# A change to a kernel

A Trainium2 kernel in raw Bass. Each change is traced through the code before it is run; then its result is given, and at the end why.

## The inputs

From the reference program:

~~~python
D_MODEL = 1024
BATCH = 1
SEQ = 256
DEPTH = 4
N_MIXERS = 3
N_MEM = 256
GRID_W = 64
HEAD_DIM = 64
ROPE_THETA = 10000.0
LN_EPS = 1e-5
RMS_EPS = 1e-6
MASK_VALUE = -1e30
FNET_GROUPS = 4
GQA_Q_HEADS = D_MODEL // HEAD_DIM
GQA_KV_HEADS = GQA_Q_HEADS // 4
Q_BLOCK = 128
DIL_PAIRS = ((128, 1), (512, 4), (2048, 16))
DIL_GROUPS = len(DIL_PAIRS)
DIL_HEADS = D_MODEL // HEAD_DIM
DIL_WIDTH = DIL_GROUPS * DIL_HEADS * HEAD_DIM
MEM_HEADS = 4
MEM_WIDTH = MEM_HEADS * HEAD_DIM
BRANCH_WIDTH = D_MODEL
INNER = BRANCH_WIDTH + MEM_WIDTH
TAIL = INNER + MEM_WIDTH
COLS_A = TAIL
COLS_B = GQA_Q_HEADS * HEAD_DIM + 2 * GQA_KV_HEADS * HEAD_DIM + TAIL
COLS_C = 3 * DIL_WIDTH + TAIL
N_LAYERS_A = (DEPTH + 2) // 3
N_LAYERS_B = (DEPTH + 1) // 3
N_LAYERS_C = DEPTH // 3
DEEPNORM_ALPHA = (2.0 * DEPTH) ** 0.25
DEEPNORM_BETA = (8.0 * DEPTH) ** -0.25
DEPTH_2 = 2
CHUNK = 128
D_MIX = D_MODEL
GMLP_HEADS = 4
GMLP_HEAD_DIM = 64
GMLP_W = GMLP_HEADS * GMLP_HEAD_DIM
SSD_HEADS = 6
def setup_inputs(seed=0):
    out = dict(first_inputs(seed))
    for name, value in second_inputs(seed + 1).items():
        if name != "x":
            out[name + "_2"] = value
    return out
def setup_inputs(seed=0):
    import zlib
    import numpy as np
    out = dict(_drawn_inputs(seed))
    spreads = {}
    factors = {'mem': 2.999,
     'w_mem_kv': 2.778,
     'q_norm_g': 8.0,
     'k_norm_g': 8.0,
     'gmlp_v_norm_g_2': 21.351,
     'gmlp_b_s_2': 8.0,
     'ssd_conv_b_2': 2.865,
     'ssd_norm_g_2': 4.023,
     'mla_q_norm_g_2': 8.0,
     'mla_kv_norm_g_2': 8.0,
     'final_norm_g_2': 22.465,
     'norm_mlp_g_2': 2.864}
    for name, (base, spread) in spreads.items():
        noise = np.random.default_rng([zlib.crc32(name.encode()), seed]).standard_normal(out[name].shape)
        drawn = base * np.exp(spread * noise) if base else spread * noise
        out[name] = __import__('jax').numpy.asarray(drawn.astype(out[name].dtype))
    for name, factor in factors.items():
        out[name] = (out[name] * factor).astype(out[name].dtype)
    return out
~~~

## The kernel

This version passes the check below. Parts that the changes do not touch are left out, as marked.

~~~python
from contextlib import ExitStack
import numpy as np
import concourse.bass as bass
from concourse import mybir
F32 = mybir.dt.float32
F32R = mybir.dt.float32r
I32 = mybir.dt.int32
ACT = mybir.ActivationFunctionType
ALU = mybir.AluOpType
AX = mybir.AxisListType
P = 128
S = 256
NB = S // P
D = 1024
KT = D // P
# ... lines 16 to 18 left out
BIG = 3.0e38
# ... lines 20 to 25 left out
PROBS = 4
# ... lines 27 to 29 left out
GW = D // 4
DIL_W = 3 * D
# ... lines 32 to 46 left out
HALF = GW // 2 + 1
RAW_SLOTS = 3
SPLIT_SLOTS = 3
# ... lines 50 to 101 left out
def build(nc, A, out):
    _, n_kept = constants()
    with ExitStack() as ctx:
# ... lines 105 to 109 left out
        h_hi = sb("h_hi", [P, KT, S], F32R)
        h_lo = sb("h_lo", [P, KT, S], F32R)
# ... lines 112 to 114 left out
        dft_hi = sb("dft_hi", [P, 2, 2 * HALF], F32R)
        dft_lo = sb("dft_lo", [P, 2, 2 * HALF], F32R)
# ... lines 117 to 121 left out
        N_COL_A, N_COL_B = 80, 106
        col_a = sb("col_a", [P, N_COL_A])
        col_b = sb("col_b", [P, N_COL_B])
# ... lines 125 to 128 left out
        split_t = sb("split_t", [P, 2, 512])
# ... lines 130 to 132 left out
        bank = [ctx.enter_context(nc.psum_tensor(f"bank{i}", [P, 512], F32)) for i in range(8)]
# ... lines 134 to 136 left out
        ident = K("ident")
        class Steps:
            def __init__(self, name):
                self.sem = ctx.enter_context(nc.semaphore(name))
                self.order, self.made, self.unit = {}, 0, {}
                every.append(self)
            def at(self, key):
                return self.order.setdefault(key, len(self.order) + 1)
            def after(self, key):
                return self.sem, self.at(key)
            def next(self, key):
                self.made += 1
                assert self.at(key) == self.made, (key, self.at(key), self.made)
                self.unit[key] = len(units) - 1
                return 1
        every = []
        product_done = Steps("product_done")
# ... lines 154 to 159 stand in the diff
        w_rounded = Steps("w_rounded")
        w_split = Steps("w_split")
        tables_rounded = Steps("tables_rounded")
        tables_split = Steps("tables_split")
        a_exp = Steps("a_exp")
        row_stats = Steps("row_stats")
# ... lines 166 to 168 left out
        rows_normal = Steps("rows_normal")
        rows_normal_v = Steps("rows_normal_v")
        h_rounded = Steps("h_rounded")
        h_ready = Steps("h_ready")
# ... lines 173 to 181 left out
        rope_read = Steps("rope_read")
        values_read = Steps("values_read")
        tokens_read = Steps("tokens_read")
        spectrum_read = Steps("spectrum_read")
# ... lines 186 to 216 left out
        unit_done = {}
        open_unit = {}
        down_done = {}
        left = {}
# ... lines 221 to 233 left out
        rows_b = arena[0:N_COL_B, 7428:7428 + P]
# ... lines 235 to 275 left out
        def S_(at, n):
            return stat[:, at:at + n]
# ... lines 278 to 282 left out
        def ln_cols(i):
            if i == 0:
                return col_a[:, 0:8], col_a[:, 8:16]
            return col_a[:, 16 + 8 * (i - 1):24 + 8 * (i - 1)], col_a[:, 48 + 8 * (i - 1):56 + 8 * (i - 1)]
        col_at, n_b = {}, 0
# ... lines 288 to 300 left out
        def rows_of(w, k0, kts, c0, n):
            return w[k0:k0 + kts * P, c0:c0 + n].rearrange("(k p) n -> p k n", p=P), kts, n
        LAYERS = [("a", 0), ("b", 0), ("c", 0), ("a", 1)]
        LAYER_NAMES = [f"{k}{j}" for k, j in LAYERS] + [("d0", "mix")]
        BY_SCALAR = [(0, 0), (0, 1), (1, 1)]
        C_SECTIONS = [("qk", 0), ("v", 0), ("qk", 1), ("gates",), ("qk", 2), ("v", 1), ("qk", 3)]
        C_EARLY_GATES = (4, 0, 1, "qm")
        C_PAIRS = [("d", 0, b) for b in range(NB)] + [("d", 1, b) for b in range(NB)] + [("d", 2, b) for b in range(NB)] + [("d", 3, b) for b in range(NB)]
# ... lines 309 to 316 left out
        C_BANK = {}
# ... lines 318 to 329 left out
        def attention_order(n, lags=LONG, steps="stv"):
            lag = dict(zip("stv", (0, *lags)))
            for i in range(n + lags[-1]):
# ... lines 333 to 338 stand in the diff
        B_CHUNK_BANK = ((2, 3), (0, 2), (0, 1))
        def b_out_key(L, q):
            if q % 2 == 0:
# ... lines 342 to 346 left out
        def _(pe):
            def unit(source):
                u = len(units)
                units.append(source)
                pe.wait_ge(w_split.sem, w_split.at(u))
                slot, (_, kts, n) = u % SPLIT_SLOTS, source
                return u, [w[:, slot, 0:kts * n].rearrange("p (k n) -> p k n", k=kts) for w in (w_hi, w_lo)]
            def mm3(o, lhs, rhs, start, stop):
                nc.tensor.matmul(o, lhs[0], rhs[0], start=start, stop=False)
                nc.tensor.matmul(o, lhs[0], rhs[1], start=False, stop=False)
                return nc.tensor.matmul(o, lhs[1], rhs[0], start=False, stop=stop)
            def hT(k, b=None):
                cols = slice(0, S) if b is None else slice(b * P, (b + 1) * P)
                return h_hi[:, k, cols], h_lo[:, k, cols]
            def rT(k, b=None):
                cols = slice(0, S) if b is None else slice(b * P, (b + 1) * P)
# ... lines 363 to 375 left out
            def feature_major(key, b, source, act, reader=act_read, hidden=None):
# ... lines 377 to 383 left out
                step = kts if hidden is None else 2
# ... lines 385 to 393 left out
            def token_major(keys, banks, sources, act, reader=act_read, hidden=None, opened=True, closed=True):
# ... lines 395 to 400 left out
                for s, source in enumerate(sources):
                    u, w = unit(source)
                    _, kts, n = source
                    step = kts if hidden is None else 2
                    for k2, b in [(k2, b) for k2 in range(0, kts, step) for b in range(NB)]:
# ... lines 406 to 413 left out
                        if last_unit and closed:
                            i.then_inc(product_done.sem, product_done.next(keys[b]))
                        elif b == NB - 1:
                            i.then_inc(product_done.sem, product_done.next(("unit", u)))
# ... lines 418 to 427 left out
            def hidden_from_rows(L, b0):
                for b in range(NB):
                    for j in range(4):
                        if b == 0:
                            pe.wait_ge(rows_normal.sem, rows_normal.at((L, 0, j // 2)))
                            if b0 + j in left:
                                pe.wait_ge(*left[b0 + j])
                            left[b0 + j] = tiles_read.after((L, "zt", j))
                        elif j < 2:
                            pe.wait_ge(rows_normal_v.sem, rows_normal_v.at(L))
                        else:
                            pe.wait_ge(rows_normal.sem, rows_normal.at((L, 1, 1)))
                        for m in range(2):
                            k = 2 * j + m
# ... lines 442 to 447 stand in the diff
                        pe.wait_ge(*left[4 + j])
                    left[4 + j] = tiles_read.after((L, "zt", j))
                    for b in range(NB):
                        pe.wait_ge(dve_read.sem, dve_read.at((*added, n, b)))
                        for m in range(2):
                            k = 2 * j + m
                            i = nc.tensor.transpose(bank[4 + j][:, m * S + b * P:m * S + (b + 1) * P], x[:, b, k * P:(k + 1) * P], ident)
                    i.then_inc(product_done.sem, product_done.next((L, "zt", j)))
# ... lines 456 to 466 left out
            def out_unit(L, i, n, k0, kts, bs=range(NB)):
# ... lines 468 to 470 left out
                for b in bs:
# ... lines 472 to 477 left out
                    elif b == NB - 1:
                        m.then_inc(product_done.sem, product_done.next(("unit", u)))
# ... lines 480 to 487 left out
            nc.tensor.transpose(bank[0][:, 0:N_COL_A], rows_a, ident[0:N_COL_A, 0:N_COL_A])\
                .then_inc(product_done.sem, product_done.next(("cols", "a")))
# ... lines 490 to 496 left out
            left[5] = act_read.after(("mem", "v"))
            o = bank[5]
            for b in range(NB):
                for k in range(KT):
                    i = mm3(o[:, b * MEM_W:(b + 1) * MEM_W], rT(k, b), [a[:, k, :] for a in w], k == 0, k == KT - 1)
            i.then_inc(product_done.sem, product_done.next(("mem", "v")))
            unit_done[u] = ("mem", "v")
            for li, (kind, j) in enumerate(LAYERS):
# ... lines 505 to 514 stand in the diff
                    def spectrum():
# ... lines 516 to 532 stand in the diff
                        pe.wait_ge(dve_read.sem, dve_read.at((L, "f1", t, 1)))
                        n_b = A_SPECTRUM_BANK[t]
                        if n_b in left:
                            pe.wait_ge(*left[n_b])
                        left[n_b] = out_read.after((L, "f2", t))
                        o = bank[n_b]
# ... lines 539 to 603 left out
                    out_unit(L, li, 1, 8, 2)
                    out_unit(L, li, 1, 0, 4)
                    out_unit(L, li, 0, 4, 4)
                    out_unit(L, li, 1, 4, 4)
                elif kind == "b":
                    w = A["w_in_b"][0]
# ... lines 610 to 630 stand in the diff
                            for b in range(NB):
                                pe.wait_ge(roped.sem, roped.at((L, "q", t0 // 2, b)))
                            transposes((L, "qt", t), B_TURN_BANK[t % 2],
                                       [qkv[:, b, m * P:(m + 1) * P] for m in (2 * t, 2 * t + 1) for b in range(NB)], act_read)
# ... lines 635 to 685 left out
                            pair_turned(q - 2)
                        if q < len(B_PAIRS):
                            pair_scores(q)
# ... lines 689 to 697 stand in the diff
                    turn_k()
                    heads(1)
                    half_chunk(1, 1)
# ... lines 701 to 728 left out
                    out_unit(L, li, 1, 8, 2, (0,))
                    residual(L, 1, (1,))
                    out_unit(L, li, 1, 8, 2, (1,))
                    out_unit(L, li, 1, 0, 4)
                    out_unit(L, li, 0, 4, 4)
# ... lines 734 to 759 stand in the diff
                        banks = [C_BANK["v", vh, g, b] for b in range(NB)]
                        u, (hi, lo) = unit(rows_of(w, kh * 512, 4, 2 * DIL_W + g * D + vh * 512, 512))
                        for b in range(NB):
                            if kh == 0:
                                if banks[b] in left:
                                    pe.wait_ge(*left[banks[b]])
                                left[banks[b]] = values_read.after((L, "v", vh, g, b))
# ... lines 767 to 770 left out
                            elif b == 1:
                                m.then_inc(product_done.sem, product_done.next(("unit", u)))
# ... lines 773 to 805 left out
                    def pair_turned(q):
                        for par in range(2):
                            pe.wait_ge(probs_scaled.sem, probs_scaled.at((L, q, par)))
                            pr = c_slot(q, par)
                            cols = [b * S + k * P for k in range(2) for b in range(NB)] if C_PAIRS[q][0] == "m" else [k * P for k in range(4)]
# ... lines 811 to 902 left out
                    out_unit(L, li, 1, 8, 2, (0,))
                    out_unit(L, li, 1, 0, 4, (0,))
                    pair_values(q + 3)
                    residual(L, 1, (1,))
                    out_unit(L, li, 1, 8, 2, (1,))
# ... lines 908 to 914 stand in the diff
                for b in range(NB):
                    n_b = 2 * b + n
                    if j % 2 == 0:
                        if n_b in left:
                            pe.wait_ge(*left[n_b])
                        left[n_b] = act_read.after(("x", b, n))
# ... lines 921 to 947 left out
                            i.then_inc(product_done.sem, product_done.next(("unit", u)))
# ... lines 949 to 1116 left out
                            i.then_inc(product_done.sem, product_done.next(("unit", u)))
# ... lines 1118 to 1251 left out
        def _(act):
            def round_unit(u):
                _, kts, n = units[u]
                act.wait_ge(w_loaded[u % RAW_SLOTS], 16 * sum(len(units[n][0].shape) - 2 for n in range(u % RAW_SLOTS, u + 1, RAW_SLOTS)))
                if u >= SPLIT_SLOTS:
                    act.wait_ge(product_done.sem, product_done.at(unit_done[u - SPLIT_SLOTS]))
                nc.scalar.activation(w_hi[:, u % SPLIT_SLOTS, 0:kts * n], w_raw[:, u % RAW_SLOTS, 0:kts * n], ACT.Copy).then_inc(w_rounded.sem, w_rounded.next(u))
# ... lines 1259 to 1261 left out
            def evac(key, dst, src, func=ACT.Copy, scale=1.0, bias=0.0, ahead=SPLIT_SLOTS):
                round_weights(key, ahead)
                act.wait_ge(product_done.sem, product_done.at(key))
                args = {} if func == ACT.Copy else {"bias": bias}
                nc.scalar.activation(dst, src, func, scale=scale, **args).then_inc(act_read.sem, act_read.next(key))
            def flat2(a):
                return a.rearrange("p a b -> p (a b)")
            def hidden_hi(L, nxt, tiles, tiles_there):
                for j in range(4):
# ... lines 1271 to 1276 stand in the diff
                nc.scalar.activation(flat2(r_hi[:, 2 * j:2 * j + 2, :]), bank[4 + j][:, :], ACT.Copy).then_inc(split_hi.sem, split_hi.next(("mem", j)))
            round_unit(1)
            evac(("cols", "a"), col_a[:], bank[0][:, 0:N_COL_A])
            act.wait_ge(x_loaded, 256)
            for b, n in BY_SCALAR:
                act.wait_ge(row_stats.sem, row_stats.at(("in", b)))
                nc.scalar.activation(z[:, b, n * 512:(n + 1) * 512], x_in[:, b, n * 512:(n + 1) * 512], ACT.Identity,
                                     scale=S_(8 + b, 1), bias=S_(10 + b, 1)).then_inc(rows_normal.sem, rows_normal.next(("in", b, n)))
            hidden_hi("in", "a0", split_t, tiles_read)
            act.wait_ge(ident_loaded, 16)
            act.wait_ge(consts_loaded, 32)
            nc.scalar.activation(flat2(dft_hi[:, :, :]), const_once, ACT.Copy)
            nc.scalar.activation(ident_r[:], ident, ACT.Copy).then_inc(tables_rounded.sem, tables_rounded.next(0))
            evac(("mem", "k"), flat2(mkT[:, :, :]), bank[4][:, :])
            evac(("mem", "v"), flat2(mv[:, :, :]), bank[5][:, :])
# ... lines 1292 to 1304 stand in the diff
                        round_weights((L, "s", q, 1), SPLIT_SLOTS - 1)
                        for par in range(2):
                            act.wait_ge(product_done.sem, product_done.at((L, "s", q, par)))
                            act.wait_ge(row_max.sem, row_max.at((L, q, par)))
                            for b in range(NB):
                                n = 4 * (q % 3) + 2 * par + b
                                ins = nc.scalar.activation(b_slot(q, par)[:, b * S:(b + 1) * S], bank[4 + par][:, b * S:(b + 1) * S], ACT.Exp,
                                                           bias=S_(256 + n, 1), accum_out=S_(268 + n, 1))
# ... lines 1313 to 1336 left out
                elif kind == "b":
# ... lines 1338 to 1350 left out
                    def heads(q):
# ... lines 1352 to 1357 left out
                        if q < len(B_PAIRS):
                            round_weights((L, "s", q, 1), SPLIT_SLOTS - 1)
                            for par in range(2):
# ... lines 1361 to 1364 left out
                                for b in range(NB):
                                    n = 4 * (q % 3) + 2 * par + b
                                    ins = nc.scalar.activation(b_slot(q, par)[:, b * S:(b + 1) * S], bank[4 + par][:, b * S:(b + 1) * S], ACT.Exp,
                                                               bias=S_(256 + n, 1), accum_out=S_(268 + n, 1))
# ... lines 1369 to 1405 left out
                else:
                    def pair_exp(q):
                        kind, _, _ = C_PAIRS[q]
                        round_weights((L, "s", q, 1), 0)
                        for par in range(2):
# ... lines 1411 to 1421 left out
                            else:
                                act.wait_ge(dve_read.sem, dve_read.at((L, "s", q, par)))
                                nc.scalar.activation(pr, pr, ACT.Exp, scale=-1.0,
                                                     bias=S_(16 + 4 * sl, 1), accum_out=S_(32 + 4 * sl, 1)).then_inc(exp_done.sem, exp_done.next((L, q, par)))
# ... lines 1426 to 1465 left out
                    def v_section(vh, turned, before):
                        for i in range(6):
                            heads("v", vh, i, turned=(turned, 2) if i == before else None)
                            if i % 2:
                                if (vh, i) == (1, 1):
                                    act.wait_ge(product_done.sem, product_done.at((L, "ao", 1)))
                                for b in range(NB):
# ... lines 1473 to 1475 left out
                                    nc.scalar.activation(cv[:, b, i // 2, :], bank[C_BANK["v", vh, i // 2, b]][:, :], ACT.Copy).then_inc(values_read.sem, values_read.next(key))
# ... lines 1477 to 1480 left out
                    for n, u in enumerate(C_EARLY_GATES):
                        heads("gates", n, turned=(1, 2) if n == 1 else None)
                        if u == "qm":
                            round_weights((L, "qm"), 1)
                            act.wait_ge(product_done.sem, product_done.at((L, "qm")))
                            nc.scalar.activation(flat2(c_qmT), bank[C_BANK["gates", n, 0]][:, :], ACT.Copy, scale=0.125).then_inc(gate_read.sem, gate_read.next((L, "qm")))
# ... lines 1487 to 1503 left out
                        if q == C_TAIL + 1:
                            gate_raw(3, 2)
                    pair_turned(C_TAIL + 3)
# ... lines 1507 to 1519 stand in the diff
                if square_sum.made:
                    act.wait_ge(square_sum.sem, square_sum.made)
                nc.scalar.activation(squares, a, ACT.Square, accum_out=total).then_inc(square_sum.sem, square_sum.next(key))
            def half_squares(L, key, b, n):
                cols = slice(n * 512, (n + 1) * 512)
                row_squares(z[:, b, cols], x[:, b, cols], S_(2 * b + n, 1), (L, key, b, n))
            for l in range(2):
# ... lines 1527 to 1536 left out
                else:
# ... lines 1538 to 1540 left out
                    for n in range(2):
                        for b in range(NB):
                            act.wait_ge(dve_read.sem, dve_read.at(("d0", "dn", n, b)))
# ... lines 1544 to 1549 left out
                def pair_exp(p):
                    for h in (2 * p, 2 * p + 1):
# ... lines 1552 to 1554 left out
                        for b, (c0, c1) in enumerate(((0, P), (P, P + S))):
# ... lines 1556 to 1559 left out
                            nc.scalar.activation(prob[:, h % PROBS, c0:c1], masked[:, h % 2, c0:c1], ACT.Exp, scale=-1.0,
                                                        bias=S_(16 + 4 * (h % PROBS) + b, 1), accum_out=S_(32 + 4 * (h % PROBS) + b, 1)).then_inc(exp_done.sem, exp_done.next((L, h, b)))
# ... lines 1562 to 1635 left out
                act.wait_ge(product_done.sem, product_done.at((L, "at")))
                nc.scalar.activation(flat2(r_hi[:, 0:2, :]), bank[GATING_BANK][:, :], ACT.Copy).then_inc(split_hi.sem, split_hi.next((L, "at")))
# ... lines 1638 to 1675 left out
        def _(dve):
# ... lines 1677 to 1684 left out
            def product(key, ahead=SPLIT_SLOTS - 1):
                weights(key, ahead)
                dve.wait_ge(product_done.sem, product_done.at(key))
# ... lines 1688 to 1696 left out
            MUL, ADD, SUB = ALU.mult, ALU.add, ALU.subtract
# ... lines 1698 to 1709 left out
            def split_hidden(L, nxt, b0, gain, shift, natural=False, js=range(4), next_gain=None):
                tiles = split_t if next_gain is None else masked
                for j in range(js[0], js[-1] + 2):
                    if j in js:
                        product((L, "zt", j))
                        if j >= 2:
                            dve.wait_ge(h_ready.sem, h_ready.at((nxt, j - 2)))
                        if next_gain is not None and j >= 2:
                            product(("xt", 0) if j == 2 else ("x", 1, 0))
                        t = split_t[:, j % 2, :]
                        for m in range(2):
                            k = 2 * j + m
                            src, dst = bank[b0 + j][:, m * S:(m + 1) * S], t[:, m * S:(m + 1) * S]
                            if natural:
                                src = src.rearrange("p (a b c) -> p a b c", a=4, b=4)
                                dst = dst.rearrange("p (c b a) -> p a b c", a=4, b=4)
                            if shift is None:
                                ins = v.tensor_scalar(dst, src, gain[:, k:k + 1], None, MUL)
                            else:
                                ins = v.tensor_scalar(dst, src, gain[:, k:k + 1], shift[:, k:k + 1], MUL, ADD)
                        ins.then_inc(tiles_read.sem, tiles_read.next((L, "zt", j)))
                        if next_gain is not None:
                            dve.wait_ge(tiles_read.sem, tiles_read.made)
                            for m in range(2):
                                half = slice(m * S, (m + 1) * S)
                                ins = v.tensor_scalar(masked[:, j % 2, half], t[:, half], next_gain[:, 2 * j + m:2 * j + m + 1], None, MUL)
                            ins.then_inc(tiles_gained.sem, tiles_gained.next((L, "zt", j)))
                    if j - 1 in js:
                        pair = slice(2 * j - 2, 2 * j)
                        there = tiles_read if next_gain is None else tiles_gained
                        dve.wait_ge(there.sem, there.at((L, "zt", j - 1)))
                        dve.wait_ge(h_rounded.sem, h_rounded.at((nxt, j - 1)))
# ... lines 1742 to 1747 stand in the diff
                    stt(t, y, a, y, MUL, MUL)
                    if three < 768.0:
                        stt(y, t, three, y, SUB, MUL)
                return v.scalar_tensor_tensor(y, t, three, y, SUB, MUL)
            def row_norm(L, b, factor=1.0):
# ... lines 1753 to 1756 left out
                v.scalar_tensor_tensor(S_(10 + b, 1), mean, -1.0, S_(8 + b, 1), MUL, MUL).then_inc(row_stats.sem, row_stats.next((L, b)))
            def normal_half(L, src):
                v.tensor_scalar(z[:, 1, 0:512], src, S_(154, 1), S_(9, 1), SUB, MUL).then_inc(rows_normal_v.sem, rows_normal_v.next(L))
            def gated(L, j, key, src, parts=range(3), ahead=SPLIT_SLOTS - 1):
                t, pair = split_t[:, 0, :], slice(2 * j, 2 * j + 2)
                for part in parts:
                    if part == 0:
                        product(key, ahead)
                        v.scalar_tensor_tensor(t, src, 1.0 / ALPHA, flat2(gate[:, pair, :]), MUL, MUL).then_inc(out_read.sem, out_read.next(key))
                    elif part == 1:
                        dve.wait_ge(out_read.sem, out_read.at(key))
                        v.tensor_copy(flat2(r_hi[:, pair, :]), t).then_inc(gated_hi.sem, gated_hi.next((L, j)))
                    else:
                        dve.wait_ge(gated_hi.sem, gated_hi.at((L, j)))
                        v.tensor_tensor(flat2(r_lo[:, pair, :]), t, flat2(r_hi[:, pair, :]).bitcast(F32), SUB).then_inc(r_ready.sem, r_ready.next((L, j)))
                        dve.wait_ge(r_ready.sem, r_ready.made)
# ... lines 1773 to 1788 left out
            dve.wait_ge(act_read.sem, act_read.at(("cols", "a")))
            split_hidden("in", "a0", 0, *ln_cols(0))
# ... lines 1791 to 1793 left out
            v.tensor_tensor(flat2(dft_lo[:, :, :]), const_once, flat2(dft_hi[:, :, :]).bitcast(F32), SUB).then_inc(tables_split.sem, tables_split.next("lo"))
            for li, (kind, j) in enumerate(LAYERS):
                L = f"{kind}{j}"
# ... lines 1797 to 1803 stand in the diff
                        for par in range(2):
                            product((L, "s", q, par), 1)
                            v.tensor_reduce(S_(256 + 4 * q + 2 * par, 2), bank[4 + par][:, :].rearrange("p (b k) -> p b k", b=NB), AX.X, ALU.max, negate=True)\
# ... lines 1807 to 1816 left out
                    for of in (4, 0, 1, 2, 3):
                        key, n_b = ((L, "mo"), B_OUT_BANK) if of == 4 else ((L, "f2", of), A_SPECTRUM_BANK[of])
# ... lines 1819 to 2004 left out
                for n in range(2):
                    for b in range(NB):
                        product((L, "wo", n, b))
# ... lines 2008 to 2017 stand in the diff
                product(key)
                xx = x[:, b, n * 512:(n + 1) * 512]
                ins = v.tensor_tensor(xx, xx, o[:, :], ADD) if factor is None else v.scalar_tensor_tensor(xx, o[:, :], factor, xx, MUL, ADD)
                ins.then_inc(dve_read.sem, dve_read.next(key))
# ... lines 2022 to 2028 left out
            for l in range(2):
# ... lines 2030 to 2032 left out
                def latent(i, nm, a, c0, n):
# ... lines 2034 to 2039 left out
                    dve.wait_ge(latent_normal.sem, latent_normal.made)
                val, low, dt = S_(256, 12), S_(76, 12), S_(452, 12)
                def step_inputs():
# ... lines 2043 to 2046 left out
                    dve.wait_ge(steps_in.sem, steps_in.made)
# ... lines 2048 to 2339 left out
~~~

## The check

Each version is built for the chip and then run in the instruction-level simulator with its race detector on. The run must end, and the outputs must be finite and agree with the reference within bounds. A version can fail by a data race, a semaphore race, a deadlock, NaN or inf, wrong values, a read of memory that it has not written, or a refusal by the build. The simulator fills memory that was never written with NaN and refuses most reads of bytes that still belong to an earlier tile.

## Change 1, to the kernel above

~~~diff
--- before.py
+++ after.py
@@ -154,6 +154,7 @@
         act_read = Steps("act_read")
         dve_read = Steps("dve_read")
         tiles_read = Steps("tiles_read")
+        tiles_scaled = Steps("tiles_scaled")
         state_read = Steps("state_read")
         gating_read = Steps("gating_read")
         out_read = Steps("out_read")
@@ -333,6 +334,8 @@
                 for what in steps:
                     if 0 <= i - lag[what] < n:
                         yield what, i - lag[what]
+        def f1_bank(j, g, b):
+            return 2 * (g % 3) + b if j == 0 else g
         A_GATE_BANK, A_SPECTRUM_BANK = (2, 5, 1, 2, 7), (0, 4, 6, 7)
         B_PAIRS = [("m", p) for p in range(2)] + [("h", p) for p in range(8)]
         B_OUT_BANK, B_TURN_BANK = 7, (3, 6)
@@ -442,6 +445,41 @@
                             i = nc.tensor.transpose(bank[b0 + j][:, m * S + b * P:m * S + (b + 1) * P], z[:, b, k * P:(k + 1) * P], ident)
                         if b == NB - 1:
                             i.then_inc(product_done.sem, product_done.next((L, "zt", j)))
+            def turn_rows(L, b):
+                for j in range(4):
+                    n_b = 4 + j
+                    if b == 1 and j < 2:
+                        pe.wait_ge(rows_normal_v.sem, rows_normal_v.at(L))
+                    else:
+                        pe.wait_ge(rows_normal.sem, rows_normal.at((L, b, j // 2)))
+                    if n_b in left:
+                        pe.wait_ge(*left[n_b])
+                    left[n_b] = (tiles_scaled if b == 0 else tiles_read).after((L, "zt", b, j))
+                    for k in (2 * j, 2 * j + 1):
+                        i = nc.tensor.transpose(bank[n_b][:, k % 2 * P:(k % 2 + 1) * P], z[:, b, k * P:(k + 1) * P], ident)
+                    i.then_inc(product_done.sem, product_done.next((L, "zt", b, j)))
+            def chunk_by_halves(before, L, keys, banks, sources, reader):
+                opened = []
+                for b in range(NB):
+                    if banks[b] in left:
+                        pe.wait_ge(*left[banks[b]])
+                    left[banks[b]] = reader.after(keys[b])
+                    for kh in range(2):
+                        if b == 0:
+                            opened.append(unit(sources[kh]))
+                        u, (hi, lo) = opened[kh]
+                        for k in range(4):
+                            if k % 2 == 0:
+                                pe.wait_ge(h_ready.sem, h_ready.at((L, b, 2 * kh + k // 2)))
+                            m = mm3(bank[banks[b]][:, :], hT(4 * kh + k, b), (hi[:, k, :], lo[:, k, :]), kh + k == 0, kh == 1 and k == 3)
+                        if kh == 1:
+                            m.then_inc(product_done.sem, product_done.next(keys[b]))
+                            unit_done[u] = keys[b]
+                        elif b == 1:
+                            m.then_inc(product_done.sem, product_done.next(("unit", u)))
+                            unit_done[u] = ("unit", u)
+                        else:
+                            turn_rows(before, 1)
             def stream_tiles(L, added, n):
                 for j in (2 * n, 2 * n + 1):
                     if 4 + j in left:
@@ -505,10 +543,10 @@
                 L = f"{kind}{j}"
                 if li == 1:
                     pe.wait_ge(rows_b_loaded, 16 * ROW_B_DMAS)
-                    if 3 in left:
-                        pe.wait_ge(*left[3])
-                    left[3] = act_read.after(("cols", "b"))
-                    nc.tensor.transpose(bank[3][:, 0:N_COL_B], rows_b, ident[0:N_COL_B, 0:N_COL_B])\
+                    if 2 in left:
+                        pe.wait_ge(*left[2])
+                    left[2] = act_read.after(("cols", "b"))
+                    nc.tensor.transpose(bank[2][:, 0:N_COL_B], rows_b, ident[0:N_COL_B, 0:N_COL_B])\
                         .then_inc(product_done.sem, product_done.next(("cols", "b")))
                 if kind == "a":
                     w = A["w_in_a"][j]
@@ -516,17 +554,18 @@
                         if j == 0:
                             pe.wait_ge(consts_loaded, 32)
                             pe.wait_ge(tables_split.sem, tables_split.at("lo"))
-                        for g in range(4):
-                            for b in range(NB):
-                                n_b = 2 * (g % 3) + b
-                                if n_b in left:
-                                    pe.wait_ge(*left[n_b])
-                                left[n_b] = (spectrum_read if b == 0 else dve_read).after((L, "f1", g, b))
-                                if j == 1 and b == 0:
-                                    pe.wait_ge(h_ready.sem, h_ready.at((L, g)))
-                                for k in range(2):
-                                    i = mm3(bank[n_b][:, 0:2 * HALF], hT(2 * g + k, b), (dft_hi[:, k, :], dft_lo[:, k, :]), k == 0, k == 1)
-                                i.then_inc(product_done.sem, product_done.next((L, "f1", g, b)))
+                        for g, b in [(g, b) for g in range(4) for b in range(NB)] if j == 0 else [(g, b) for b in range(NB) for g in range(4)]:
+                            n_b = f1_bank(j, g, b)
+                            if n_b in left:
+                                pe.wait_ge(*left[n_b])
+                            left[n_b] = (spectrum_read if b == 0 else dve_read).after((L, "f1", g, b))
+                            if j == 1:
+                                pe.wait_ge(h_ready.sem, h_ready.at((L, b, g)))
+                            for k in range(2):
+                                i = mm3(bank[n_b][:, 0:2 * HALF], hT(2 * g + k, b), (dft_hi[:, k, :], dft_lo[:, k, :]), k == 0, k == 1)
+                            i.then_inc(product_done.sem, product_done.next((L, "f1", g, b)))
+                            if (j, b, g) == (1, 0, 1):
+                                turn_rows(LAYER_NAMES[li - 1], 1)
                     def tokens(t):
                         dt = K("dft_tok").rearrange("p (b s c) -> p b s c", b=NB, s=3)
                         pe.wait_ge(spectrum_read.sem, spectrum_read.at((L, "f1", t, 0)))
@@ -610,21 +649,17 @@
                     def half_chunk(c, kh):
                         banks = B_CHUNK_BANK[c]
                         u, (hi, lo) = unit(rows_of(w, kh * 512, 4, c * 512, 512))
-                        step = 2 if c == 2 else 4
-                        for k2 in range(0, 4, step):
-                            if c == 2:
-                                pe.wait_ge(h_ready.sem, h_ready.at((L, 2 * kh + k2 // 2)))
-                            for b in range(NB):
-                                if kh + k2 == 0:
-                                    if banks[b] in left:
-                                        pe.wait_ge(*left[banks[b]])
-                                    left[banks[b]] = tokens_read.after((L, "p", c, b))
-                                for k in range(k2, k2 + step):
-                                    m = mm3(bank[banks[b]][:, :], hT(4 * kh + k, b), (hi[:, k, :], lo[:, k, :]), kh + k == 0, kh == 1 and k == 3)
-                                if kh == 1 and k2 + step == 4:
-                                    m.then_inc(product_done.sem, product_done.next((L, "p", c, b)))
-                                elif k2 + step == 4 and b == 1:
-                                    m.then_inc(product_done.sem, product_done.next(("unit", u)))
+                        for b in range(NB):
+                            if kh == 0:
+                                if banks[b] in left:
+                                    pe.wait_ge(*left[banks[b]])
+                                left[banks[b]] = tokens_read.after((L, "p", c, b))
+                            for k in range(4):
+                                m = mm3(bank[banks[b]][:, :], hT(4 * kh + k, b), (hi[:, k, :], lo[:, k, :]), kh + k == 0, kh == 1 and k == 3)
+                            if kh == 1:
+                                m.then_inc(product_done.sem, product_done.next((L, "p", c, b)))
+                            elif b == 1:
+                                m.then_inc(product_done.sem, product_done.next(("unit", u)))
                         unit_done[u] = (L, "p", c, 1) if kh == 1 else ("unit", u)
                     def turn_q(t0):
                         for t in (t0, t0 + 1):
@@ -689,9 +724,10 @@
                     def gate(u, b, halves=range(2)):
                         for half in halves:
                             feature_half((L, "gate", u), b, rows_of(w, 0, KT, 1536 + u * 256, 256), half, gate_read)
-                    for c in (2, 0):
-                        for kh in range(2):
-                            half_chunk(c, kh)
+                    chunk_by_halves(LAYER_NAMES[li - 1], L, [(L, "p", 2, b) for b in range(NB)], B_CHUNK_BANK[2],
+                                    [rows_of(w, kh * 512, 4, 1024, 512) for kh in range(2)], tokens_read)
+                    for kh in range(2):
+                        half_chunk(0, kh)
                     feature_major((L, "qm"), 1, rows_of(w, 0, KT, 1536 + INNER, MEM_W), hT)
                     heads(0)
                     half_chunk(1, 0)
@@ -734,26 +770,29 @@
                     out_unit(L, li, 1, 4, 4)
                 else:
                     w = A["w_in_c"][0]
+                    def qk_source(c, g, kh):
+                        at = g * D + c * 256
+                        return w[kh * 512:(kh + 1) * 512, 0:2 * DIL_W].rearrange("(k p) (s n) -> p k s n", p=P, s=2)[:, :, :, at:at + 256], 4, 512
                     def half_chunk(c, i):
                         g, kh = i // 2, i % 2
                         banks = [C_BANK["qk", c, g, b] for b in range(NB)]
-                        at = g * D + c * 256
-                        u, (hi, lo) = unit((w[kh * 512:(kh + 1) * 512, 0:2 * DIL_W].rearrange("(k p) (s n) -> p k s n", p=P, s=2)[:, :, :, at:at + 256], 4, 512))
-                        step = 2 if (c, g) == (0, 0) else 4
-                        for k2 in range(0, 4, step):
-                            if step == 2:
-                                pe.wait_ge(h_ready.sem, h_ready.at((L, 2 * kh + k2 // 2)))
-                            for b in range(NB):
-                                if kh + k2 == 0:
-                                    if banks[b] in left:
-                                        pe.wait_ge(*left[banks[b]])
-                                    left[banks[b]] = rope_read.after((L, "p", c, g, b))
-                                for k in range(k2, k2 + step):
-                                    m = mm3(bank[banks[b]][:, :], hT(4 * kh + k, b), (hi[:, k, :], lo[:, k, :]), kh + k == 0, kh == 1 and k == 3)
-                                if kh == 1 and k2 + step == 4:
-                                    m.then_inc(product_done.sem, product_done.next((L, "p", c, g, b)))
-                                elif k2 + step == 4 and b == 1:
-                                    m.then_inc(product_done.sem, product_done.next(("unit", u)))
+                        if (c, g) == (0, 0):
+                            if kh == 0:
+                                chunk_by_halves(LAYER_NAMES[li - 1], L, [(L, "p", c, g, b) for b in range(NB)], banks,
+                                                [qk_source(c, g, k) for k in range(2)], rope_read)
+                            return
+                        u, (hi, lo) = unit(qk_source(c, g, kh))
+                        for b in range(NB):
+                            if kh == 0:
+                                if banks[b] in left:
+                                    pe.wait_ge(*left[banks[b]])
+                                left[banks[b]] = rope_read.after((L, "p", c, g, b))
+                            for k in range(4):
+                                m = mm3(bank[banks[b]][:, :], hT(4 * kh + k, b), (hi[:, k, :], lo[:, k, :]), kh + k == 0, kh == 1 and k == 3)
+                            if kh == 1:
+                                m.then_inc(product_done.sem, product_done.next((L, "p", c, g, b)))
+                            elif b == 1:
+                                m.then_inc(product_done.sem, product_done.next(("unit", u)))
                         unit_done[u] = (L, "p", c, g, 1) if kh == 1 else ("unit", u)
                     def half_values(vh, i):
                         g, kh = i // 2, i % 2
@@ -908,7 +947,13 @@
                     out_unit(L, li, 1, 0, 4, (1,))
                     out_unit(L, li, 0, 4, 4)
                     out_unit(L, li, 1, 4, 4)
-                hidden_from_rows(L, 4)
+                if li < len(LAYERS) - 1:
+                    for b in range(NB):
+                        for j in range(4):
+                            h_ready.at((LAYER_NAMES[li + 1], b, j))
+                    turn_rows(L, 0)
+                else:
+                    hidden_from_rows(L, 4)
             for j in range(4):
                 pe.wait_ge(tiles_read.sem, tiles_read.at((L, "zt", j)))
                 n = j // 2
@@ -1271,6 +1316,30 @@
                     act.wait_ge(tiles_there.sem, tiles_there.at((L, "zt", j)))
                     nc.scalar.activation(flat2(h_hi[:, 2 * j:2 * j + 2, :]), tiles[:, j % 2, :], ACT.Copy)\
                         .then_inc(h_rounded.sem, h_rounded.next((nxt, j)))
+            def tile_slot(j):
+                return split_t[:, j // 2, j % 2 * 256:j % 2 * 256 + 256].rearrange("p (m s) -> p m s", m=2)
+            def half_hi(nxt, b, j, there):
+                act.wait_ge(there.sem, there.made if there is tiles_scaled else there.at((L, "zt", b, j)))
+                nc.scalar.activation(h_hi[:, 2 * j:2 * j + 2, b * P:(b + 1) * P], tile_slot(j), ACT.Copy).then_inc(h_rounded.sem, h_rounded.next((nxt, b, j)))
+            def normal_rows(L, b, n):
+                act.wait_ge(row_stats.sem, row_stats.at((L, b)))
+                nc.scalar.activation(z[:, b, n * 512:(n + 1) * 512], bank[2 * n + b][:, :], ACT.Identity,
+                                     scale=S_(8 + b, 1), bias=S_(10 + b, 1)).then_inc(rows_normal.sem, rows_normal.next((L, b, n)))
+            def hidden_halves_hi(L, nxt, gain, shift):
+                normal_rows(L, 0, 0)
+                normal_rows(L, 0, 1)
+                for j in range(4):
+                    if j == 2:
+                        normal_rows(L, 1, 1)
+                    act.wait_ge(product_done.sem, product_done.at((L, "zt", 0, j)))
+                    for m in range(2):
+                        k = 2 * j + m
+                        ins = nc.scalar.activation(tile_slot(j)[:, m, :], bank[4 + j][:, m * P:(m + 1) * P], ACT.Identity,
+                                                   scale=gain[:, k:k + 1], bias=shift[:, k:k + 1])
+                    ins.then_inc(tiles_scaled.sem, tiles_scaled.next((L, "zt", 0, j)))
+                    half_hi(nxt, 0, j, tiles_scaled)
+                for j in range(4):
+                    half_hi(nxt, 1, j, tiles_read)
             round_unit(0)
             for j in range(4):
                 act.wait_ge(product_done.sem, product_done.at(("mem", "t", j)))
@@ -1292,13 +1361,13 @@
             for li, (kind, j) in enumerate(LAYERS):
                 L = f"{kind}{j}"
                 if li == 1:
-                    evac(("cols", "b"), col_b[:], bank[3][:, 0:N_COL_B])
+                    evac(("cols", "b"), col_b[:], bank[2][:, 0:N_COL_B])
                 if kind == "a":
                     def spectrum():
                         for g in range(4):
                             round_weights((L, "f1", g, 0), 1)
                             act.wait_ge(product_done.sem, product_done.at((L, "f1", g, 0)))
-                            o = bank[2 * (g % 3)][:, 0:2 * HALF].rearrange("p (s k) -> p s k", s=2)
+                            o = bank[f1_bank(j, g, 0)][:, 0:2 * HALF].rearrange("p (s k) -> p s k", s=2)
                             nc.scalar.activation(spectra[:, 0, g, 0, :, :], o[:, :, 0:P], ACT.Copy)
                             nc.scalar.activation(spectra[:, 0, g, 1, :, :], o[:, :, P:0:-1], ACT.Copy).then_inc(spectrum_read.sem, spectrum_read.next((L, "f1", g, 0)))
                     def pair_exp(q):
@@ -1507,13 +1576,11 @@
                     act.wait_ge(gate_read.sem, gate_read.at((L, "gate", 3)))
                     nc.scalar.activation(flat2(gate[:, 6:8, :]), flat2(gate[:, 6:8, :]), ACT.Silu).then_inc(gate_ready.sem, gate_ready.next((L, "late")))
                 round_weights((L, "wo", 1, 0), SPLIT_SLOTS - 1)
-                for b, n in BY_SCALAR:
-                    act.wait_ge(row_stats.sem, row_stats.at((L, b)))
-                    nc.scalar.activation(z[:, b, n * 512:(n + 1) * 512], bank[2 * n + b][:, :], ACT.Identity,
-                                         scale=S_(8 + b, 1), bias=S_(10 + b, 1)).then_inc(rows_normal.sem, rows_normal.next((L, b, n)))
                 if li < len(LAYERS) - 1:
-                    hidden_hi(L, LAYER_NAMES[li + 1], split_t, tiles_read)
+                    hidden_halves_hi(L, LAYER_NAMES[li + 1], *ln_cols(li + 1))
                 else:
+                    for b, n in BY_SCALAR:
+                        normal_rows(L, b, n)
                     hidden_hi(L, LAYER_NAMES[li + 1], masked, tiles_gained)
                 round_weights((L, "wo", 1, 1))
             def row_squares(squares, a, total, key):
@@ -1742,6 +1809,29 @@
                         v.tensor_tensor(flat2(h_lo[:, pair, :]), tiles[:, (j - 1) % 2, :], flat2(h_hi[:, pair, :]).bitcast(F32), SUB)\
                             .then_inc(h_ready.sem, h_ready.next((nxt, j - 1)))
                 dve.wait_ge(h_ready.sem, h_ready.made)
+            def tile_slot(j):
+                return split_t[:, j // 2, j % 2 * 256:j % 2 * 256 + 256].rearrange("p (m s) -> p m s", m=2)
+            def hidden_halves(L, nxt, gain, shift):
+                def half_lo(b, j):
+                    pair, cols = slice(2 * j, 2 * j + 2), slice(b * P, (b + 1) * P)
+                    dve.wait_ge(h_rounded.sem, h_rounded.at((nxt, b, j)))
+                    v.tensor_tensor(h_lo[:, pair, cols], tile_slot(j), h_hi[:, pair, cols].bitcast(F32), SUB).then_inc(h_ready.sem, h_ready.next((nxt, b, j)))
+                half_lo(0, 0)
+                normal_half(L, bank[1][:, :])
+                for j in range(1, 4):
+                    half_lo(0, j)
+                for j in range(5):
+                    if j < 4:
+                        product((L, "zt", 1, j), 1)
+                        dve.wait_ge(h_ready.sem, h_ready.at((nxt, 0, j)))
+                        for m in range(2):
+                            k = 2 * j + m
+                            ins = v.tensor_scalar(tile_slot(j)[:, m, :], bank[4 + j][:, m * P:(m + 1) * P], gain[:, k:k + 1], shift[:, k:k + 1], MUL, ADD)
+                        ins.then_inc(tiles_read.sem, tiles_read.next((L, "zt", 1, j)))
+                    if j:
+                        dve.wait_ge(tiles_read.sem, tiles_read.at((L, "zt", 1, j - 1)))
+                        half_lo(1, j - 1)
+                dve.wait_ge(h_ready.sem, h_ready.made)
             def rsqrt_col(y, a, t):
                 ts(y.bitcast(I32), a.bitcast(I32), -0.5, float(0x5F3759DF - 2 ** 31), MUL, ADD)
                 for three in (3.0, 12.0, 768.0):
@@ -1797,7 +1887,7 @@
                 if kind == "a":
                     for g in range(4):
                         product((L, "f1", g, 1))
-                        o = bank[2 * (g % 3) + 1][:, 0:2 * HALF].rearrange("p (s k) -> p s k", s=2)
+                        o = bank[f1_bank(j, g, 1)][:, 0:2 * HALF].rearrange("p (s k) -> p s k", s=2)
                         v.tensor_copy(spectra[:, 1, g, 0, :, :], o[:, :, 0:P])
                         v.tensor_copy(spectra[:, 1, g, 1, :, :], o[:, :, P:0:-1]).then_inc(dve_read.sem, dve_read.next((L, "f1", g, 1)))
                     for q in range(2):
@@ -2008,10 +2098,10 @@
                         link(v.bn_stats(S_(128 + 12 * b + 6 * n, 6), bank[2 * n + b][:, :]))
                         if n == 1:
                             row_norm(L, b, factor=ALPHA)
-                normal_half(L, bank[1][:, :])
                 if li < len(LAYERS) - 1:
-                    split_hidden(L, LAYER_NAMES[li + 1], 4, *ln_cols(li + 1))
+                    hidden_halves(L, LAYER_NAMES[li + 1], *ln_cols(li + 1))
                 else:
+                    normal_half(L, bank[1][:, :])
                     dve.wait_ge(act_read.sem, act_read.at(("cols", "b")))
                     split_hidden(L, LAYER_NAMES[li + 1], 4, *ln_cols(li + 1), natural=True, next_gain=col("mix", 0))
             def add_rows(key, n, b, o, factor=None):
~~~

### Trace

1. Hunks in order.
- New semaphore `tiles_scaled`; new `f1_bank(j, g, b)`.
- PE gains `turn_rows` (banks 4 to 7, columns 0 to 255) and `chunk_by_halves` (two units open at once).
- Transpose of `rows_b` moves from bank 3 to bank 2.
- `spectrum` for j == 1 runs b-major in banks 0 to 3, calling `turn_rows(..., 1)` after (g, b) = (1, 0).
- The b layer's chunk 2 and the c layer's chunk (0, 0) go through `chunk_by_halves`; other chunks lose their step loop.
- End of layer: `h_ready.at` pre-registers 8 keys, then `turn_rows(L, 0)`; the last layer keeps `hidden_from_rows`.
- ACT: `tile_slot`, `half_hi`, `normal_rows`, `hidden_halves_hi`; cols-b evacuation reads bank 2; the spectrum bank follows `f1_bank`.
- DVE: `hidden_halves`; `normal_half` moves inside it; the spectrum bank follows `f1_bank`.

2. Do the semaphore orders match, given that `next` asserts `self.at(key) == self.made`? PE is traced first. `h_ready` is registered (nxt,0,0..3), (nxt,1,0..3). DVE increments through `half_lo(0,0)`, `half_lo(0,1..3)`, then `half_lo(1,0..3)`: equal. `tiles_read` is registered by `turn_rows(L, 1)` for j = 0..3, and DVE makes the same order. `tiles_scaled` has only b = 0, j = 0..3. ACT's `rows_normal` order is (0,0), (0,1), (1,1), the old `BY_SCALAR` order. `spectrum_read` and `dve_read` still go by rising g within each b. Orders agree.

3. Are old-form `h_ready` keys still asked for in layers b0, c0 or a1? The printed b and c chunks no longer do. The a-layer calls after `spectrum` are left out; the printed j == 1 waits in the old `spectrum` suggest that it was the first reader there. Nothing printed asks for a stale key.

4. Weight slots, with ul the last out unit, u0 = ul+1 and u1 = ul+2. PE needs u0 and u1 split before b = 0 finishes. ACT runs `round_weights((L, "wo", 1, 0), SPLIT_SLOTS - 1)`, that is up to ul+2, before the hidden part; `round_unit(ul+2)` waits only for unit ul-1. DVE's `product((L, "wo", n, b))` has ahead 2, so it splits up to ul+2 as well. `product((L, "zt", 1, j), 1)` carries unit u0 in b0 and c0, reaching u1, and ul in a1, reaching ul+1. Neither goes beyond what ACT has rounded. This is consistent with the ahead being 1: a 2 would ask for ul+3 while ACT is still inside `hidden_halves_hi`.

5. Slot release. `round_unit(u0+3)` waits for `unit_done[u0]` = ("unit", u0), incremented in the b = 1, kh = 0 group, after the last read of u0. `unit_done[u1]` is first keys[0], then overwritten by keys[1], the last read; ACT is traced after PE and sees only keys[1]. No early overwrite of `w_hi`.

6. Is there a cycle between PE, ACT and DVE in b0? PE: `turn_rows(a0, 0)` needs rows_normal (0,0), (0,1). The cols-b transpose waits for left[2], bank 2 being the bank of (b, n) = (0, 1), normalised early by ACT. Chunk 2, b = 0, kh = 0 takes bank 0 and h_ready (0,0), (0,1). ACT: rows (0,0), (0,1), tiles 0 and 1, then rows (1,1), then tiles 2 and 3. DVE: `half_lo(0,0)`, `normal_half`, `half_lo(0,1..3)`. None of these waits for `turn_rows(a0, 1)`. That call then has rows_normal_v, rows_normal (1,1) and tiles_scaled (0,j), all coming without PE. Next DVE scales b = 1 and ACT's `half_hi(1, j)` proceeds; PE's b = 1 group follows. No cycle. Cols b is evacuated after `hidden_halves_hi`, and the chunk-0 claim on bank 2 waits for that `act_read`.

7. a1: (0,0) takes bank 0, (1,0) takes bank 1 after rows_normal_v, then the turn, then banks 2 and 3. With b = 1, g = 0, bank 0 waits for `spectrum_read` (f1,0,0). ACT reaches it after `half_hi(1,3)`, which needs only the turn already issued. DVE reads (g,1) from bank g: `f1_bank(1, g, 1)` = g. Both readers of a bank are separated by the PE write, so no bank is shared in time. For j == 0 the old formula gives 0,2,4,0 and 1,3,5,1, unchanged. `j` in ACT's `spectrum` closure is the layer loop variable; its call site is left out.

8. c0: the banks `C_BANK["qk", 0, 0, b]` are left out. Could they be in 4 to 7? If bank b = 0 were, `turn_rows` would wait on a `rope_read` of an unfinished product. The printed lines do not show this; it remains the unverified point. `half_chunk(0, 1)` returns at once, both sources having been consumed in order.

9. Tile bytes. `tile_slot(j)` is 256 columns at rows j//2, offsets 0 or 256: four disjoint slots filling `split_t` [2, 512]. ACT writes slot j for b = 0; the last earlier user of `split_t` is `gated` on DVE (row 0, slots 0 and 1), whose `dve.wait_ge(r_ready.sem, r_ready.made)` precedes the `row_stats` increment that ACT waits for. ACT rereads the slot after `there.made` of `tiles_scaled`, needed since same-engine order alone is not visibility. DVE overwrites slot j for b = 1 after h_rounded (0,j) in `half_lo(0, j)`, so ACT's read is done, and after `h_ready.at((nxt, 0, j))`, so its own read is done. Closed on both sides.

10. Hidden bytes. `h_hi` columns of b = 1 are written while PE reads those of b = 0: disjoint. The previous layer's reads of `h_hi` lie before zt (0,0) on PE, and the Trainium skill (TensorE: Matmul & The Clock Gate) says matmuls complete in program order. `h_lo` follows through `h_rounded`. Each PE read is covered: kh and k//2 give h_ready (b, 0..3), and later chunks follow a wait on (1,3).

11. PSUM banks 4 to 7: PE writes b = 0, ACT reads, `tiles_scaled` comes only after both m halves, PE writes b = 1, DVE reads, then left holds `tiles_read`. The PSUM page's rule of guarding by bank is met. While DVE reads bank 1 in `normal_half`, PE writes bank 0 and its claim on bank 1 must wait for left.

12. Operands. ACT's gain and shift are [P, 1] slices of `col_a`, i = 1..3, ending at column 72 of 80. ACT wrote `col_a` itself, but DVE waited for `act_read` of ("cols", "a") and later raised `row_stats`, which ACT waits for, so the read is ordered. Shapes are [128, 128] per m and [128, 2, 128] per copy. PSUM is only read by ACT and DVE, in fp32. These are legal.

13. Removed waits: the cross-layer `rows_normal` waits reappear in `turn_rows`; the `h_ready` waits of the step loop reappear in `chunk_by_halves`. `normal_half` still precedes PE's b = 1, j < 2 transposes through `rows_normal_v`. In the last layer it stays ahead of `split_hidden`.

14. Weighing: no printed line leads to a race, a cycle or a wrong operand. The riskiest new access is DVE's b = 1 write into `tile_slot(j)`, closed by `dve.wait_ge(h_ready.sem, h_ready.at((nxt, 0, j)))` behind h_rounded (0,j). What remains is a possible deadlock or build assertion in unseen lines (the `C_BANK` values, `hidden=` arguments). The forecast is a pass.

Verdict before the run: it passes the check (chance of passing: 83 in 100).

### Result

The version passed the check. It also gave the right result on a Trainium2 chip.

## Why change 1 passed

A near version failed with a data race:

~~~text
PsumBankConflict: PSUM bank conflict (core 0): Activation READ(bank4) and the earlier PE WRITE(bank4) both use PSUM bank 4, partitions 0-31, and nothing orders them: the earlier instruction is PE instruction #685 and engine Activation is only synchronized with PE instructions through #683.
Prior Instruction I-830 :  PE Matmult out=[dt.float32@bank4_set+384:[[512, 128], [1, 128]]] in=[dt.float32@const_set:[[4096, 128], [1, 128]], dt.float32@arena_set+2432:[[9676, 128], [1, 128]]] start_tensor_calc=True stop_tensor_calc=True is_transpose=True tile_size=(128, 128) tile_position=(0, 0)  update:S[product_done]++1
[cut]
~~~

From that version to this one (the hunks that bear on the fault; 4 others are left out):

~~~diff
--- before.py
+++ after.py
@@ -446,16 +448,14 @@
             def turn_rows(L, b):
                 for j in range(4):
-                    n_b = 4 + 2 * b + j // 2
+                    n_b = 4 + j
                     if b == 1 and j < 2:
                         pe.wait_ge(rows_normal_v.sem, rows_normal_v.at(L))
                     else:
                         pe.wait_ge(rows_normal.sem, rows_normal.at((L, b, j // 2)))
-                    if j % 2 == 0:
-                        if n_b in left:
-                            pe.wait_ge(*left[n_b])
-                        (tiles_scaled if b == 0 else tiles_read).at((L, "zt", b, j))
-                        left[n_b] = (tiles_scaled if b == 0 else tiles_read).after((L, "zt", b, j + 1))
+                    if n_b in left:
+                        pe.wait_ge(*left[n_b])
+                    left[n_b] = (tiles_scaled if b == 0 else tiles_read).after((L, "zt", b, j))
                     for k in (2 * j, 2 * j + 1):
-                        i = nc.tensor.transpose(bank[n_b][:, k % 4 * P:(k % 4 + 1) * P], z[:, b, k * P:(k + 1) * P], ident)
+                        i = nc.tensor.transpose(bank[n_b][:, k % 2 * P:(k % 2 + 1) * P], z[:, b, k * P:(k + 1) * P], ident)
                     i.then_inc(product_done.sem, product_done.next((L, "zt", b, j)))
             def chunk_by_halves(before, L, keys, banks, sources, reader):
@@ -1335,5 +1335,5 @@
                     for m in range(2):
                         k = 2 * j + m
-                        ins = nc.scalar.activation(tile_slot(j)[:, m, :], bank[4 + j // 2][:, k % 4 * P:(k % 4 + 1) * P], ACT.Identity,
+                        ins = nc.scalar.activation(tile_slot(j)[:, m, :], bank[4 + j][:, m * P:(m + 1) * P], ACT.Identity,
                                                    scale=gain[:, k:k + 1], bias=shift[:, k:k + 1])
                     ins.then_inc(tiles_scaled.sem, tiles_scaled.next((L, "zt", 0, j)))
@@ -1823,9 +1823,9 @@
                 for j in range(5):
                     if j < 4:
-                        product((L, "zt", 1, j))
+                        product((L, "zt", 1, j), 1)
                         dve.wait_ge(h_ready.sem, h_ready.at((nxt, 0, j)))
                         for m in range(2):
                             k = 2 * j + m
-                            ins = v.tensor_scalar(tile_slot(j)[:, m, :], bank[6 + j // 2][:, k % 4 * P:(k % 4 + 1) * P], gain[:, k:k + 1], shift[:, k:k + 1], MUL, ADD)
+                            ins = v.tensor_scalar(tile_slot(j)[:, m, :], bank[4 + j][:, m * P:(m + 1) * P], gain[:, k:k + 1], shift[:, k:k + 1], MUL, ADD)
                         ins.then_inc(tiles_read.sem, tiles_read.next((L, "zt", 1, j)))
                     if j:
~~~

The easiest place to break was the transposed rows' banks. PE runs ahead: after tile j it signals `product_done` and goes straight on to j + 1 while ACT reads tile j. In the passing version `n_b = 4 + j` gives each j its own bank. A bank's next write, for b = 1, comes only after `left[n_b] = (tiles_scaled if b == 0 else tiles_read).after((L, "zt", b, j))` has been waited for, and ACT makes that increment after both m reads.

The near version had `n_b = 4 + 2 * b + j // 2`, so j = 0 and j = 1 both used bank 4, and the `left` wait stood under `if j % 2 == 0`. The message's PE write is at `bank4_set+384`. That is k % 4 = 3, so k = 3 and j = 1. ACT is synchronized only through #683, likely k = 1, the end of j = 0, and #685 is two transposes later. ACT's read of j = 0 met it: I-830 carries the `product_done` increment of j = 1, and a read of j = 1 would have waited for it. The columns were disjoint, but the rule counts the bank. That rule is stated by the message and by the Trainium skill's PSUM page (bank × quadrant).

The DVE read from `bank[6 + j // 2]` had the same pattern for b = 1 (not run).

The trace in hindsight. The forecast was right. Step 11 decided it: one bank per j, guarded by `tiles_scaled` and then `tiles_read`. It did not spell out that PE's write of j + 1 during ACT's read of j goes to another bank.

Step 6 has false words: `tiles_scaled (0,j)`, "all coming without PE". ACT makes that increment after waiting for `product_done` of (L, "zt", 0, j), which is PE work. It was issued earlier in `turn_rows(L, 0)`, so the conclusion of no cycle stands.

Step 3 (a-layer calls), step 4 (`weights`), step 8 (`C_BANK`) and step 9 (the last earlier user of `split_t`) rested partly on left-out lines. The pass settles the doubts about stale keys, the c banks and a build assertion or deadlock; the chip's result was right too.

To carry over. When transposes or products for several tiles are issued ahead of their reader, check that between the signal that the reader waits for and the reader's release no other tile is written to the same PSUM bank and quadrant, even in disjoint columns, and that the bank's reuse wait names the last read of it.
